# Grouped RMS norm of the SSM output: mean of squares through an all-partition fp32r matmul, replacing the per-token column, GpSimd root and transpose chain

A Trainium2 kernel in raw Bass, reviewed for correctness before it was run.

## The reference

~~~python
import jax, jax.numpy as jnp
from jax import lax
import numpy as np
D_MODEL = 2048
BATCH = 1
SEQ = 256
DEPTH = 1
SSM_EXPAND = 2
D_INNER = SSM_EXPAND * D_MODEL
SSM_HEAD_DIM = 64
SSM_HEADS = D_INNER // SSM_HEAD_DIM
SSM_GROUPS = 8
SSM_STATE = 128
SSM_CONV = 4
SSM_CHUNK = 128
SSM_GN = SSM_GROUPS * SSM_STATE
SSM_CONV_DIM = D_INNER + 2 * SSM_GN
ATTN_HEADS = 32
ATTN_KV_HEADS = 4
ATTN_HEAD_DIM = 64
ATTN_GROUP = ATTN_HEADS // ATTN_KV_HEADS
ATTN_WIDTH = ATTN_HEADS * ATTN_HEAD_DIM
KV_WIDTH = ATTN_KV_HEADS * ATTN_HEAD_DIM
WINDOW = 128
N_BRANCH = 2
D_FF = 5632
FFN_CONV = 3
NORM_EPS = 1e-5
IN_SPLITS = (D_INNER, D_INNER + SSM_CONV_DIM, D_INNER + SSM_CONV_DIM + SSM_HEADS,
             D_INNER + SSM_CONV_DIM + SSM_HEADS + ATTN_WIDTH,
             D_INNER + SSM_CONV_DIM + SSM_HEADS + ATTN_WIDTH + KV_WIDTH,
             D_INNER + SSM_CONV_DIM + SSM_HEADS + ATTN_WIDTH + 2 * KV_WIDTH)
IN_PROJ_DIM = D_INNER + SSM_CONV_DIM + SSM_HEADS + ATTN_WIDTH + 2 * KV_WIDTH + N_BRANCH * D_MODEL
kernel_name = "hybrid_ssd_swa_gated_convffn"
def rms_norm(x, w):
    xf = x.astype(jnp.float32)
    y = xf * lax.rsqrt(jnp.mean(xf * xf, axis=-1, keepdims=True) + NORM_EPS)
    return (y * w.astype(jnp.float32)).astype(x.dtype)
def causal_dwconv(x, w, b):
    k, c = w.shape
    y = lax.conv_general_dilated(x, w[:, None, :].astype(x.dtype), window_strides=(1,),
                                 padding=[(k - 1, 0)], dimension_numbers=('NWC', 'WIO', 'NWC'),
                                 feature_group_count=c)
    return y + b.astype(x.dtype)
def ssd_chunked(xh, dt, a, bm, cm):
    f32 = jnp.float32
    b, s, h, p = xh.shape
    g, n = bm.shape[-2:]
    r = h // g
    l = SSM_CHUNK
    c = s // l
    x = (xh.astype(f32) * dt[..., None]).reshape(b, c, l, g, r, p)
    ad = (dt * a).reshape(b, c, l, g, r).transpose(0, 3, 4, 1, 2)
    bc = bm.astype(f32).reshape(b, c, l, g, n)
    cc = cm.astype(f32).reshape(b, c, l, g, n)
    a_cum = jnp.cumsum(ad, axis=-1)
    causal = jnp.tril(jnp.ones((l, l), dtype=bool))
    seg = a_cum[..., :, None] - a_cum[..., None, :]
    decay = jnp.exp(jnp.where(causal, seg, -jnp.inf))
    cb = jnp.einsum('bclgn,bcsgn->bcgls', cc, bc)
    y_diag = jnp.einsum('bcgls,bgrcls,bcsgrp->bclgrp', cb, decay, x)
    decay_states = jnp.exp(a_cum[..., -1:] - a_cum)
    chunk_states = jnp.einsum('bclgn,bgrcl,bclgrp->cbgrpn', bc, decay_states, x)
    chunk_decay = jnp.exp(a_cum[..., -1]).transpose(3, 0, 1, 2)
    def step(state, inp):
        st_c, dec_c = inp
        return state * dec_c[..., None, None] + st_c, state
    init = jnp.zeros((b, g, r, p, n), f32)
    _, prev_states = lax.scan(step, init, (chunk_states, chunk_decay))
    y_off = jnp.einsum('bclgn,cbgrpn,bgrcl->bclgrp', cc, prev_states, jnp.exp(a_cum))
    return (y_diag + y_off).reshape(b, s, h, p)
def sliding_window_attention(q, k, v, sinks):
    f32 = jnp.float32
    b, s, _ = q.shape
    nb = s // WINDOW
    qb = q.reshape(b, nb, WINDOW, ATTN_KV_HEADS, ATTN_GROUP, ATTN_HEAD_DIM)
    kb = k.reshape(b, nb, WINDOW, ATTN_KV_HEADS, ATTN_HEAD_DIM)
    vb = v.reshape(b, nb, WINDOW, ATTN_KV_HEADS, ATTN_HEAD_DIM)
    shift = ((0, 0), (1, 0), (0, 0), (0, 0), (0, 0))
    kcat = jnp.concatenate([jnp.pad(kb[:, :-1], shift), kb], axis=2)
    vcat = jnp.concatenate([jnp.pad(vb[:, :-1], shift), vb], axis=2)
    scores = jnp.einsum('bnqkrd,bnjkd->bkrnqj', qb, kcat).astype(f32) * (ATTN_HEAD_DIM ** -0.5)
    qi = jnp.arange(WINDOW)[:, None]
    kj = jnp.arange(2 * WINDOW)[None, :]
    dist = (qi - kj + WINDOW)
    key_pos = jnp.arange(nb)[:, None, None] * WINDOW - WINDOW + kj[None]
    valid = (dist >= 0) & (dist < WINDOW) & (key_pos >= 0)
    slopes = jnp.exp2(-8.0 / ATTN_HEADS * jnp.arange(1, ATTN_HEADS + 1, dtype=f32))
    bias = -slopes.reshape(ATTN_KV_HEADS, ATTN_GROUP)[:, :, None, None, None] * dist.astype(f32)
    logits = jnp.where(valid, scores + bias, -jnp.inf)
    sink = sinks.astype(f32).reshape(1, ATTN_KV_HEADS, ATTN_GROUP, 1, 1, 1)
    m = jnp.maximum(jnp.max(logits, axis=-1, keepdims=True), sink)
    pexp = jnp.exp(logits - m)
    probs = pexp / (jnp.sum(pexp, axis=-1, keepdims=True) + jnp.exp(sink - m))
    out = jnp.einsum('bkrnqj,bnjkd->bnqkrd', probs.astype(v.dtype), vcat)
    return out.reshape(b, s, ATTN_WIDTH)
def token_mixer(u, w_in, ssm_conv_w, ssm_conv_b, dt_bias, a_log, d_skip, ssm_norm_w,
                attn_sinks, w_ssm_out, w_attn_out, w_o):
    f32 = jnp.float32
    b, s, _ = u.shape
    z, xbc, dt_raw, q, k, v, gate_logits = jnp.split(u @ w_in, IN_SPLITS, axis=-1)
    xbc = jax.nn.silu(causal_dwconv(xbc, ssm_conv_w, ssm_conv_b))
    xs, bm, cm = jnp.split(xbc, (D_INNER, D_INNER + SSM_GN), axis=-1)
    dt = jax.nn.softplus(dt_raw.astype(f32) + dt_bias.astype(f32))
    a = -jnp.exp(a_log.astype(f32))
    xh = xs.reshape(b, s, SSM_HEADS, SSM_HEAD_DIM)
    y = ssd_chunked(xh, dt, a, bm.reshape(b, s, SSM_GROUPS, SSM_STATE),
                    cm.reshape(b, s, SSM_GROUPS, SSM_STATE))
    y = y + d_skip.astype(f32)[:, None] * xh.astype(f32)
    gs = D_INNER // SSM_GROUPS
    y = y.reshape(b, s, SSM_GROUPS, gs) * jax.nn.silu(z.astype(f32)).reshape(b, s, SSM_GROUPS, gs)
    y = y * lax.rsqrt(jnp.mean(y * y, axis=-1, keepdims=True) + NORM_EPS)
    y = (y.reshape(b, s, D_INNER) * ssm_norm_w.astype(f32)).astype(u.dtype)
    y_ssm = y @ w_ssm_out
    y_attn = sliding_window_attention(q, k, v, attn_sinks) @ w_attn_out
    g_ssm, g_attn = jnp.split(jax.nn.sigmoid(gate_logits), N_BRANCH, axis=-1)
    return (g_ssm * y_ssm + g_attn * y_attn) @ w_o
def conv_ffn(u, w_ffn_in, ffn_conv_w, ffn_conv_b, w_ffn_out):
    gate, val = jnp.split(u @ w_ffn_in, 2, axis=-1)
    h = jax.nn.gelu(causal_dwconv(gate, ffn_conv_w, ffn_conv_b), approximate=False) * val
    return h @ w_ffn_out
def setup_inputs(seed: int = 0) -> dict:
    key = jax.random.key(seed)
    ks = jax.random.split(key, 20)
    f32 = jnp.float32
    L = DEPTH
    def nrm(k, shape, scale):
        return jax.random.normal(k, shape, f32) * scale
    dt0 = jnp.exp(jax.random.uniform(ks[5], (L, SSM_HEADS), f32, np.log(1e-3), np.log(1e-1)))
    dt_bias = dt0 + jnp.log(-jnp.expm1(-dt0))
    return {
        'x': nrm(ks[0], (BATCH, SEQ, D_MODEL), 1.0),
        'attn_norm_w': 1.0 + nrm(ks[1], (L, D_MODEL), 0.02),
        'w_in': nrm(ks[2], (L, D_MODEL, IN_PROJ_DIM), D_MODEL ** -0.5),
        'ssm_conv_w': nrm(ks[3], (L, SSM_CONV, SSM_CONV_DIM), SSM_CONV ** -0.5),
        'ssm_conv_b': nrm(ks[4], (L, SSM_CONV_DIM), 0.02),
        'dt_bias': dt_bias,
        'a_log': jnp.log(jax.random.uniform(ks[6], (L, SSM_HEADS), f32, 1.0, 16.0)),
        'd_skip': 1.0 + nrm(ks[7], (L, SSM_HEADS), 0.02),
        'ssm_norm_w': 1.0 + nrm(ks[8], (L, D_INNER), 0.02),
        'attn_sinks': nrm(ks[9], (L, ATTN_HEADS), 0.5),
        'w_ssm_out': nrm(ks[10], (L, D_INNER, D_MODEL), D_INNER ** -0.5),
        'w_attn_out': nrm(ks[11], (L, ATTN_WIDTH, D_MODEL), ATTN_WIDTH ** -0.5),
        'w_o': nrm(ks[12], (L, D_MODEL, D_MODEL), D_MODEL ** -0.5),
        'ffn_norm_w': 1.0 + nrm(ks[13], (L, D_MODEL), 0.02),
        'w_ffn_in': nrm(ks[14], (L, D_MODEL, 2 * D_FF), D_MODEL ** -0.5),
        'ffn_conv_w': nrm(ks[15], (L, FFN_CONV, D_FF), FFN_CONV ** -0.5),
        'ffn_conv_b': nrm(ks[16], (L, D_FF), 0.02),
        'w_ffn_out': nrm(ks[17], (L, D_FF, D_MODEL), D_FF ** -0.5),
        'final_norm_w': 1.0 + nrm(ks[18], (D_MODEL,), 0.02),
    }
def reference(x, attn_norm_w, w_in, ssm_conv_w, ssm_conv_b, dt_bias, a_log, d_skip, ssm_norm_w,
              attn_sinks, w_ssm_out, w_attn_out, w_o, ffn_norm_w, w_ffn_in, ffn_conv_w, ffn_conv_b,
              w_ffn_out, final_norm_w):
    h = x
    for i in range(DEPTH):
        u = rms_norm(h, attn_norm_w[i])
        h = h + token_mixer(u, w_in[i], ssm_conv_w[i], ssm_conv_b[i], dt_bias[i], a_log[i],
                            d_skip[i], ssm_norm_w[i], attn_sinks[i], w_ssm_out[i],
                            w_attn_out[i], w_o[i])
        u = rms_norm(h, ffn_norm_w[i])
        h = h + conv_ffn(u, w_ffn_in[i], ffn_conv_w[i], ffn_conv_b[i], w_ffn_out[i])
    return rms_norm(h, final_norm_w)
_drawn_inputs = setup_inputs
def setup_inputs(seed=0):
    import zlib
    import numpy as np
    out = dict(_drawn_inputs(seed))
    spreads = {}
    factors = {'attn_norm_w': 3.119,
     'ssm_conv_b': 3.874,
     'd_skip': 64.0,
     'ssm_norm_w': 5.382,
     'attn_sinks': 12.249,
     'ffn_norm_w': 3.886,
     'ffn_conv_b': 5.672,
     'final_norm_w': 8.07}
    for name, (base, spread) in spreads.items():
        noise = np.random.default_rng([zlib.crc32(name.encode()), seed]).standard_normal(out[name].shape)
        drawn = base * np.exp(spread * noise) if base else spread * noise
        out[name] = __import__('jax').numpy.asarray(drawn.astype(out[name].dtype))
    for name, factor in factors.items():
        out[name] = (out[name] * factor).astype(out[name].dtype)
    return out
~~~

## The kernel before

This version passed the check below.

Parts that the change does not touch are left out, as marked.

~~~python
from contextlib import ExitStack
import concourse.bass as bass
from concourse import mybir
F32 = mybir.dt.float32
F32R = mybir.dt.float32r
ALU = mybir.AluOpType
ACT = mybir.ActivationFunctionType
AX = mybir.AxisListType
ds = bass.ds
P = 128
SEQ = 256
TT = SEQ // P
D = 2048
KD = D // P
DI = 4096
SH, HD = 64, 64
G, NS = 8, 128
HG = SH // G
GW = DI // G
AH, KVH = 32, 4
HK = AH // KVH
FF = 5632
TAPS, FTAPS = 4, 3
EPS = 1e-5
BIG = 3.0e38
C_Z = 0
C_X = C_Z + DI
C_B = C_X + DI
C_C = C_B + G * NS
C_DT = C_C + G * NS
C_Q = C_DT + SH
C_K = C_Q + AH * HD
C_GS = C_K + 2 * KVH * HD
C_GA = C_GS + D
SLOTS = 4
SLOT = 1024
# ... lines 37 to 39 left out
U_KV = 0
U_DT = U_KV + 8
U_G, G_UN = U_DT + 1, 20
U_X, X_UN = U_G + G_UN * G, 16
U_Q, Q_UN = U_X + X_UN, 8
U_M, M_UN, M_IT = U_Q + Q_UN * (KVH - 1), 40, D // W5
U_O = U_M + M_UN * M_IT - 8
U_F, F_UN, F_IT = U_O + 32, 8, FF // W2
U_E, E_UN, E_IT = U_F + F_UN * F_IT, 2 * (FF // P) // 2, 2
UNITS = U_E + E_UN * E_IT
KF = FF // P
OUT_COLS = slice(0, 5 * D // 8), slice(5 * D // 8, D)
HEAD_TILES = 2, 4, 5, 7, 9, 11, 13, 15
J_G = 1
J_X = J_G + 5 * G // 2
J_Q = J_X + 1
J_M = J_Q + KVH - 1
J_OA, J_OB = J_M + 2 * M_IT, J_M
H_G = 1
H_X = H_G + 5 * G
H_Q = H_X + 2
H_F = H_Q + 2 * (KVH - 1)
PC = {}
# ... lines 63 to 68 left out
PW = _at
def build(nc, x, params, w_in, w_ssm, w_attn, w_o, w_fi, w_fo, fnorm, out):
# ... lines 71 to 74 left out
    with ExitStack() as ctx:
        top = (nc.sbuf_base + 511) // 512 * 512
        end = nc.sbuf_usable_end
        def place(name, shape, at, dt=F32):
            size = 4
            for s in shape[1:]:
                size *= s
            assert at + size <= end, (name, at + size, end)
            return nc.alloc_sbuf_tensor_at(name, shape, dt, offset=at), (at + size + 31) // 32 * 32
        raw, top = place("raw", [P, SLOTS, SLOT], top)
        hi, top = place("hi", [P, SLOTS, SLOT], top, F32R)
        lo, top = place("lo", [P, SLOTS, SLOT], top, F32R)
        u_at = top
        uHL, top = place("uHL", [P, KD, 2, SEQ], top, F32R)
        par, top = place("par", [P, PW], top)
        ident, top = place("ident", [P, P], top)
        neghalf, top = place("neghalf", [P, TT], top)
        inv_w, top = place("inv_w", [P, TT], top)
        ss, top = place("ss", [P, TT, 4], top)
        ssum, top = place("ssum", [P, TT], top)
        rstd, top = place("rstd", [P, TT], top)
        rstd1, top = place("rstd1", [P, TT], top)
        rb, top = place("rb", [P, TT, P], top)
        rt, top = place("rt", [P, SEQ], top)
        region = (top + 511) // 512 * 512
        KB, NA, NSM = 1024, 48, DI // P
        acts, _ = place("acts", [P, NA, SEQ], region)
        aL, _ = place("aL", [P, NA, SEQ], region, F32R)
        aHs, _ = place("aHs", [P, NSM, SEQ], region + 48 * KB, F32R)
        aHa, _ = place("aHa", [P, NA - NSM, SEQ], region + 80 * KB, F32R)
# ... lines 105 to 112 left out
        dist, a = place("dist", [P, 3 * P], a)
        nslope, a = place("nslope", [P, AH], a)
        stat, a = place("stat", [P, 4, 6, 4], a)
        assert a <= region + 96 * KB
        kdup, a = place("kdup", [P, KVH, SEQ], region + 96 * KB)
        vtok, a = place("vtok", [P, TT, KVH * HD], a)
        qT, a = place("qT", [P, 4, SEQ], a)
        pT, a = place("pT", [P, 2, 2 * 3 * P], a)
        assert a <= region + 112 * KB
        dt_hl, _ = place("dt_hl", [P, KD, 2, SH], region + 32 * KB, F32R)
        dec, a = place("dec", [P, HG, 3, P], region + 32 * KB)
        cbm, a = place("cbm", [P, 3, P], a)
        ysum, a = place("ysum", [P, SEQ], a)
        act_rows, a = place("act_rows", [SH, SEQ], a)
        assert a <= region + 48 * KB
        cv, a = place("cv", [P, 6, SEQ], region + 48 * KB)
        sv, a = place("sv", [P, 6, SEQ], a)
        szb, a = place("szb", [P, 4, SEQ], a)
        xd, a = place("xd", [P, TT, GW], a)
        rows_b, a = place("rows_b", [P, HG, TT, P], a)
        y, a = place("y", [P, 4, SEQ], a)
        assert a <= region + 80 * KB
        ysq, a = place("ysq", [P, 4, SEQ], region + 80 * KB)
        ktok, a = place("ktok", [P, TT, KVH, 2, HD], region + 80 * KB)
        dtw, a = place("dtw", [SH, 8, SEQ], a)
        assert a <= region + 92 * KB
        cs, _ = place("cs", [P, 2, SEQ], region + 112 * KB)
        disti, _ = place("disti", [P, 3 * P], region + 112 * KB, mybir.dt.int32)
        masks, a = place("masks", [P, 3, P], tail)
        triu = masks[:, 0, :]
        strict, a = place("strict", [P, P], a)
        dtt, a = place("dtt", [P, 2, TT, SH], a)
        acol, a = place("acol", [P, 3, SH], a)
        dch, a = place("dch", [P, DI // P], a)
        assert a <= region + 120 * KB
        hb, _ = place("hb", [P, 2, SEQ], region + 120 * KB)
        cum_rows = nc.dram_tensor("cum_rows", (G, HG * SEQ), F32, kind="Internal").ap()
# ... lines 150 to 161 left out
        ps = ctx.enter_context(nc.psum_tensor("ps", [P, 8, 512], F32))
        A, B, M = 0, 2, 4
        def sem(name):
            return ctx.enter_context(nc.semaphore(name))
# ... lines 166 to 176 left out
                                                         sem("dt_turned"), sem("dtt_ready"))
        cum_done, acol_ready, cum_stored = sem("cum_done"), sem("acol_ready"), sem("cum_stored")
        k_turned, kdup_ready, k_cur, v_cur = sem("k_turned"), sem("kdup_ready"), sem("k_cur"), sem("v_cur")
        q_scaled = sem("q_scaled")
        scores_done, logits_done, max_ready = sem("scores_done"), sem("logits_done"), sem("max_ready")
        exps_done, probs_ready, probs_turned, pt_ready = (sem("exps_done"), sem("probs_ready"),
                                                          sem("probs_turned"), sem("pt_ready"))
        pv_done, attn_out = sem("pv_done"), sem("attn_out")
        sv_ready, z_scaled, rows_landed, rows_used = sem("sv_ready"), sem("z_scaled"), sem("rows_landed"), sem("rows_used")
        conv_first, conv_done, sz_ready = sem("conv_first"), sem("conv_done"), sem("sz_ready")
        decay_ready, bc_done, g_ready = sem("decay_ready"), sem("bc_done"), sem("g_ready")
        y_done, y_skipped, y_gated, y_squared = sem("y_done"), sem("y_skipped"), sem("y_gated"), sem("y_squared")
        y_summed, y_meaned, y_mean_ready, y_rstd = sem("y_summed"), sem("y_meaned"), sem("y_mean_ready"), sem("y_rstd")
        y_spread, y_rt, y_kept = sem("y_spread"), sem("y_rt"), sem("y_kept")
        ah_ready, al_ready = sem("ah_ready"), sem("al_ready")
        half_kept, cs_ready = sem("second_half_kept"), sem("cs_ready")
        sgs_ready, sga_ready = sem("sgs_ready"), sem("sga_ready")
        merged, m_turned, mh_ready, ml_ready = sem("merged"), sem("m_turned"), sem("mh_ready"), sem("ml_ready")
        gs_ready, fconv_first, fconv_done, gelu_ready = (
            sem("gs_ready"), sem("fconv_first"), sem("fconv_done"), sem("gelu_ready"))
        ht_ready, hh_ready, hl_ready = sem("ht_ready"), sem("hh_ready"), sem("hl_ready")
        tile0_done = sem("tile0_done")
        y_final, out_written = (sem("y_final_vector"), sem("y_final_scalar")), sem("out_written")
        def pcol(name, i=0, n=1):
            return par[:, ds(i + PC[name], n)]
        block = ctx.enter_context(nc.Block())
        @block.sync
        def _(sp):
# ... lines 205 to 236 left out
            def group(g, d):
                for i in range(4):
                    stream(U_G + i, d, "in", 8 * (i % 2), 8, g * NS + (C_B, C_C)[i // 2], P)
                columns(U_G + 4, d, "in", g * GW + C_X, KD)
                columns(U_G + 8, d, "in", g * GW + (C_X + W2), KD)
                columns(U_G + 12, d, "in", g * GW + C_Z, KD)
            def group_end(g, d):
                columns(U_G + 16, d, "in", g * GW + (C_Z + W2), KD)
            def row_load(g):
                sp.dma_start(rows_b[:].rearrange("p h c n -> p (h c n)"),
                             cum_rows[g:g + 1, :].to_broadcast([P, HG * SEQ])).then_inc(rows_landed, 16)
            group(0, 0)
            sp.wait_ge(acol_ready, 1)
# ... lines 250 to 260 left out
            rows(U_X + 8, 0, "in", C_GS, KD)
            with sp.Fori(1, KVH) as q:
                for j in range(2):
                    columns(U_Q + 4 * j, (q - 1) * Q_UN, "in", q * (2 * W2) + (C_Q + j * W2), KD)
            def merge_block(d, n):
                rows(U_M, d, "ssm", n, DI // P)
                rows(U_M + 16, d, "in", n + C_GA, KD)
                rows(U_M + 24, d, "attn", n, KD)
            with sp.Fori(0, M_IT - 1) as m:
                merge_block(m * M_UN, m * W5)
                rows(U_M + 32, m * M_UN, "in", m * W5 + (C_GS + W5), KD)
# ... lines 272 to 276 left out
            for j in range(1, 4):
                rows(U_O + 8 * j, 0, "o", j * W5, KD)
            sp.dma_start(fw[:], fnorm.to_broadcast([P, D])).then_inc(fw_landed, 16)
            with sp.Fori(0, F_IT) as f:
                d = f * F_UN
                columns(U_F, d, "fi", f * W2, KD)
                columns(U_F + 4, d, "fi", f * W2 + FF, KD)
            with sp.Fori(0, E_IT) as e:
                for j in range(2):
                    rows(U_E + (KF // 2) * j, e * E_UN, "fo", e * (2 * W5) + j * W5, KF)
            for t in range(TT):
                for j in range(2):
                    sp.wait_ge(y_final[j], t + 1)
                    sp.dma_start(out_v[t][:, OUT_COLS[j]], yw[:, t, OUT_COLS[j]]).then_inc(out_written, 16)
            sp.wait_ge(out_written, 16 * 2 * TT)
        @block.gpsimd
        def _(po):
            po.memset(ident[:], 0.0)
            po.drain()
            po.affine_select(out=ident[:], in_=ident[:], compare_op=ALU.not_equal, fill=1.0,
                             base=0, pattern=[[-1, P]], channel_multiplier=1).then_inc(ident_ready, 1)
            po.memset(neghalf[:], -0.5)
            po.memset(inv_w[:], 1.0 / GW)
            po.memset(masks[:], 1.0)
            po.memset(strict[:], 1.0)
            for h in range(AH):
                po.memset(nslope[:, h:h + 1], -2.0 ** (-8.0 / AH * (h + 1)))
            po.iota(disti[:, 0:P], [[-1, P]], base=0, channel_multiplier=1)
            po.iota(disti[:, P:3 * P], [[-1, 2 * P]], base=P, channel_multiplier=1)
            po.drain()
            for i in (0, 2):
                po.affine_select(out=masks[:, i, :], in_=masks[:, i, :], compare_op=ALU.is_ge, fill=0.0,
                                 base=0, pattern=[[1, P]], channel_multiplier=-1)
            po.affine_select(out=strict[:], in_=strict[:], compare_op=ALU.is_ge, fill=0.0,
                             base=-1, pattern=[[-1, P]], channel_multiplier=1)
            po.tensor_copy(dist[:], disti[:])
            po.drain()
            po.affine_select(out=dist[:, 0:P], in_=dist[:, 0:P], compare_op=ALU.is_ge, fill=BIG,
                             base=0, pattern=[[-1, P]], channel_multiplier=1)
            po.affine_select(out=dist[:, P:3 * P], in_=dist[:, P:3 * P], compare_op=ALU.is_ge, fill=BIG,
                             base=P, pattern=[[-1, 2 * P]], channel_multiplier=1)
            po.drain()
            po.affine_select(out=dist[:, P:3 * P], in_=dist[:, P:3 * P], compare_op=ALU.is_ge, fill=BIG,
                             base=-1, pattern=[[1, 2 * P]], channel_multiplier=-1).then_inc(consts_ready, 1)
            def root(n, t0=0, t1=TT):
                po.wait_ge(mean_ready, n)
                po.tensor_tensor(rstd[:, t0:t1], ssum[:, t0:t1], neghalf[:, t0:t1], ALU.pow).then_inc(rstd_ready, 1)
            root(1)
            def y_root(k):
                po.wait_ge(y_mean_ready, k + 1)
                po.tensor_tensor(rstd[:], ssum[:], neghalf[:], ALU.pow).then_inc(y_rstd, 1)
            with po.Fori(0, G) as g:
                y_root(g)
            def k_static(h):
                po.tensor_copy(kcur[:], kdup[:, ds(h, 1), :].rearrange("p a n -> p (a n)")).then_inc(k_cur, 1)
            def v_static(h):
                po.tensor_copy(vcur[:], vtok[:, :, ds(h * HD, HD)]).then_inc(v_cur, 1)
            def q_scaled_in(j, pair, n):
                po.wait_ge(pair_free[pair], n)
                q = qT[:, 2 * j:2 * j + 2, :]
                po.tensor_tensor(q, q, rt[:, None, :].to_broadcast([P, 2, SEQ]), ALU.mult).then_inc(q_scaled, 1)
            po.wait_ge(kdup_ready, 1)
            k_static(0)
            v_static(0)
            q_scaled_in(0, A, J_X + 1)
            q_scaled_in(1, B, J_X + 1)
            with po.Fori(1, KVH) as h:
                q_scaled_in(0, A, h + J_Q)
                po.wait_ge(scores_done, h * 4)
# ... lines 346 to 353 left out
        def _(act):
# ... lines 355 to 397 left out
            def att_exps(h, i):
                act.wait_ge(max_ready, h * 4 + (i + 1))
                S = stat[:, i]
# ... lines 401 to 410 left out
            def att_keep(h, i):
                act.wait_ge(pv_done, h * 4 + (i + 1))
                act.activation(acts[:, ds(h * 4 + (NSM + i), 1), :].rearrange("p a n -> p (a n)"),
                               ps[:, M + 3, SEQ:2 * SEQ], ACT.Copy).then_inc(attn_out, 1)
            def att_side(h, u, older=True, newer=True):
                if u == 1 and older:
                    att_keep(h - 1, 1)
# ... lines 418 to 466 left out
            def y_squares(k):
                act.wait_ge(y_gated, k + 1)
                act.activation(ysq[:], y[:], ACT.Square).then_inc(y_squared, 1)
            def group(g, odd, it, body):
                def release(q):
# ... lines 472 to 550 left out
            def q_second(h):
                act.wait_ge(pair_free[A], h + J_Q)
                half_keep(B, h * Q_UN + U_Q)
            def q_block(h, body, older=True):
                for u in range(Q_UN):
                    hi_of(U_Q + u, h * Q_UN)
# ... lines 557 to 562 left out
            def first_head(u):
                if u == 0:
                    gate(sgs, A, U_X + X_UN, sgs_ready)
                if u == 7:
                    act.wait_ge(y_kept, G)
                att_side(0, u, older=False)
            q_block(0, first_head, older=False)
# ... lines 570 to 694 left out
            for t in range(TT):
# ... lines 696 to 699 left out
                act.activation(yw[:, t, OUT_COLS[1]], yw[:, t, OUT_COLS[1]], ACT.Copy,
                               scale=rstd[:, t:t + 1]).then_inc(y_final[1], 1)
        @block.vector
        def _(ve):
            def lo_of(s, d):
                ve.wait_ge(hi_ready, d + (s + 1))
                ve.tensor_tensor(lo[:, s % SLOTS, :], raw[:, s % SLOTS, :], hi[:, s % SLOTS, :].bitcast(F32),
                                 ALU.subtract).then_inc(lo_ready, 1)
            def mean(n, t0=0, t1=TT):
                ve.tensor_reduce(ssum[:, t0:t1, None], ss[:, t0:t1, 0:n], op=ALU.add, axis=AX.X)
                ve.drain()
                ve.tensor_scalar(ssum[:, t0:t1], ssum[:, t0:t1], 1.0 / D, EPS, ALU.mult, ALU.add).then_inc(mean_ready, 1)
            def tile_lo(name, base, k):
                ve.wait_ge(uh_ready, base + k + 1)
                ve.scalar_tensor_tensor(out=uHL[:, k, 1, :], in0=ps[:, M + k % 4, 0:SEQ], scalar=pcol(name, k),
                                        in1=uHL[:, k, 0, :].bitcast(F32), op0=ALU.mult,
                                        op1=ALU.subtract).then_inc(u_ready, 1)
            def norm_lo(name, base, panel):
                for k in range(4 * panel, 4 * panel + 4):
# ... lines 719 to 727 left out
            def spread(n):
                ve.wait_ge(rstd_ready, n)
                ve.tensor_copy(rb[:], rstd[:, :, None].to_broadcast([P, TT, P])).then_inc(rb_ready, 1)
            def take_rt(n):
                ve.wait_ge(rt_turned, n)
                ve.tensor_copy(rt[:], ps[:, M, 0:SEQ])
                ve.drain()
            def halves(dst, pair, n):
                ve.wait_ge(half_kept, n)
                ve.tensor_tensor(dst, ps[:, pair:pair + 2, 0:SEQ], hb[:], ALU.add).then_inc(pair_free[pair], 1)
            def scaled(dst, pair, n):
                halves(dst, pair, n)
# ... lines 740 to 748 left out
            ve.tensor_tensor(dt_hl[:, :, 1, :], raw[:, U_DT % SLOTS, :].rearrange("p (k n) -> p k n", n=SH),
                             dt_hl[:, :, 0, :].bitcast(F32), ALU.subtract).then_inc(lo_ready, 1)
            W = lambda i: dtw[:, i, :]
            def dt_take():
# ... lines 753 to 810 left out
            def att_logits(h, i):
                S = stat[:, i]
# ... lines 813 to 826 left out
                ve.tensor_scalar(S[:, 1, :], S[:, 4, :], -1.0, None, ALU.mult)
                ve.tensor_tensor(pairs(S[:, 2, :]), sink, pairs(S[:, 4, :]), ALU.subtract).then_inc(max_ready, 1)
            def att_probs(h, i):
                S = stat[:, i]
# ... lines 831 to 837 left out
                ve.tensor_tensor(lg[:, i, :, P:3 * P], lg[:, i, :, P:3 * P], r[:, :, 1:2].to_broadcast([P, 2, 2 * P]),
                                 ALU.mult).then_inc(probs_ready, 1)
            def att_first(h, u, older=True):
                if u in (0, 2) and older:
                    att_probs(h - 1, 2 + u // 2)
                if u in (4, 6):
                    att_probs(h, u // 2 - 2)
            def att_side(h, u, older=True):
                if u == 0 and older:
                    att_logits(h - 1, 3)
# ... lines 848 to 851 left out
            def conv_rest(n0, tiles):
                ve.wait_ge(conv_first, n0 + 2)
                for tap in range(TAPS - 1):
                    sh = TAPS - 1 - tap
                    for i, (slot, ch) in enumerate(tiles):
                        last = ve.scalar_tensor_tensor(out=cv[:, slot, sh:SEQ], in0=cs[:, i, 0:SEQ - sh],
                                                       scalar=pcol("conv_w", ch * TAPS + tap), in1=cv[:, slot, sh:SEQ],
                                                       op0=ALU.mult, op1=ALU.add)
                        if tap == TAPS - 2 and i == 1:
                            last.then_inc(conv_done, 1)
                    ve.drain()
            def gate_scaled_z(g, odd, it, j):
                scaled(szb[:, 2 * j:2 * j + 2, :], (A, B)[(5 * odd + 3 + j) % 2], g * 5 + (H_G + 4 + j)).then_inc(z_scaled, 1)
            def group(g, odd, it, body):
                for u in range(G_UN):
                    lo_of(U_G + u, g * G_UN)
                    if u == 2 and not (isinstance(g, int) and g == 0):
                        gate_scaled_z(g - 1, 1 - odd, it, 1)
                    if u in (6, 10, 14):
# ... lines 871 to 882 left out
            def bc(t):
                return t[:, :, None].to_broadcast([P, HG, HD])
            def x_turn(k, q):
                ve.wait_ge(sv_ready, k + 1)
# ... lines 887 to 897 left out
            def ssd_blocks(k, half):
                if half == 0:
                    ve.wait_ge(decay_ready, k + 1)
                d = dec[:, 4 * half:4 * half + 4].rearrange("p h c n -> p h (c n)")
                m = cbm[:].rearrange("p c n -> p (c n)")[:, None, :].to_broadcast([P, 4, 3 * P])
                ve.tensor_tensor(d, d, m, ALU.mult).then_inc(g_ready, 1)
            def ssd_skip(k):
                ve.wait_ge(y_done, k + 1)
                for i in range(4):
                    o = (i % 2) * SEQ
                    last = ve.scalar_tensor_tensor(out=y[:, i, :], in0=sv[:, i, :], scalar=dch[:, ds(k * 4 + i, 1)],
                                                   in1=ps[:, M + 1 + i // 2, o:o + SEQ], op0=ALU.mult, op1=ALU.add)
                last.then_inc(y_skipped, 1)
            def ssd_gate(k):
                ve.wait_ge(sz_ready, k + 1)
                ve.tensor_tensor(y[:], y[:], szb[:], ALU.mult).then_inc(y_gated, 1)
            def ssd_sum(k):
                ve.wait_ge(y_squared, k + 1)
                ve.tensor_reduce(ysum[:, :, None], ysq[:].rearrange("p i n -> p n i"), op=ALU.add, axis=AX.X) \
                    .then_inc(y_summed, 1)
            def ssd_mean(k):
                ve.wait_ge(y_meaned, k + 1)
                ve.tensor_scalar(ssum[:], ps[:, M + 3, SEQ:SEQ + TT], EPS, None, ALU.add).then_inc(y_mean_ready, 1)
            def ssd_spread(k):
                ve.wait_ge(y_rstd, k + 1)
                ve.tensor_copy(rb[:], rstd[:, :, None].to_broadcast([P, TT, P])).then_inc(y_spread, 1)
            def ssd_scale(k):
                ve.wait_ge(y_rt, k + 1)
                for i in range(4):
                    last = ve.scalar_tensor_tensor(out=acts[:, ds(k * 4 + i, 1), :].rearrange("p a n -> p (a n)"),
                                                   in0=y[:, i, :], scalar=pcol("ssm_norm", k * 4 + i),
                                                   in1=ps[:, M + 3, 0:SEQ], op0=ALU.mult, op1=ALU.mult)
                last.then_inc(y_kept, 1)
            STEPS = dict(inputs=6, low=8, high=9, skip=12, gate=13, sum=17, mean=19)
            def ssd_side(k, u, at=STEPS, older=True):
                if u == 0 and older:
                    ssd_spread(k - 1)
                if u == 3 and older:
                    ssd_scale(k - 1)
                if 3 <= u < 7:
                    x_turn(k, u - 3)
                if u == at["inputs"]:
                    ve.drain()
                    ssd_inputs(k)
                    ve.drain()
                if u == at["low"]:
                    ssd_blocks(k, 0)
                if u == at["high"]:
                    ssd_blocks(k, 1)
                if u == at["skip"]:
                    ssd_skip(k)
                    ve.drain()
                if u == at["gate"]:
                    ssd_gate(k)
                if u == at["sum"]:
                    ssd_sum(k)
                if u == at["mean"]:
                    ssd_mean(k)
            group(0, 0, 0, dt_side)
            group(1, 1, 0, lambda u: ssd_side(0, u, older=False))
            with ve.Fori(1, G // 2) as it:
                for odd in range(2):
                    g = it * 2 + odd
                    group(g, odd, it, lambda u: ssd_side(g - 1, u))
            LAST_STEPS = dict(inputs=6, low=7, high=8, skip=11, gate=12, sum=13, mean=15)
            for u in range(X_UN):
                lo_of(U_X + u, 0)
                if u == 2:
                    gate_scaled_z(G - 1, 1, 0, 1)
                ssd_side(G - 1, u, LAST_STEPS)
                if u == 6:
                    halves(qT[:, 0:2, :], A, H_X + 1)
                if u == 10:
                    halves(qT[:, 2:4, :], B, H_X + 2)
            ssd_spread(G - 1)
            def q_first(h, u):
                if u == 6:
                    ve.wait_ge(scores_done, h * 4 + 2)
                    halves(qT[:, 0:2, :], A, h * 2 + (H_Q + 1))
            def q_rest(h, u):
                if u == 2:
                    ve.wait_ge(scores_done, h * 4)
                    halves(qT[:, 2:4, :], B, h * 2 + H_Q)
            def branch_lo(n, dst, src, h):
                ve.wait_ge(ah_ready, n)
                ve.tensor_tensor(dst, src, h.bitcast(F32), ALU.subtract).then_inc(al_ready, 1)
            for u in range(Q_UN):
                att_first(0, u, older=False)
                lo_of(U_Q + u, 0)
                if u == 1:
                    ssd_scale(G - 1)
                q_first(0, u)
                att_side(0, u, older=False)
            with ve.Fori(1, KVH - 1) as h:
                for u in range(Q_UN):
                    att_first(h, u)
# ... lines 994 to 1006 left out
            def merge_attn(m, done):
# ... lines 1008 to 1010 left out
                ve.drain()
                ve.tensor_tensor(mraw[:, :, ds(m * W5, W5)], mraw[:, :, ds(m * W5, W5)], sga[:], ALU.add) \
                    .then_inc(merged, 1)
            for u in range(M_UN):
# ... lines 1015 to 1039 left out
            def merged_lo(i):
                ve.wait_ge(mh_ready, i + 1)
                ve.tensor_tensor(mL[:, 4 * i:4 * i + 4, :], ps[:, M:M + 4, 0:SEQ],
                                 mH[:, 4 * i:4 * i + 4, :].bitcast(F32), ALU.subtract).then_inc(ml_ready, 1)
            last = (M_IT - 1) * M_UN
            for u in range(M_UN - 8):
# ... lines 1046 to 1055 left out
            def add_panel(done, pair, j):
                ve.wait_ge(unit_used, done)
                cols = slice(j * W5, (j + 1) * W5)
                ve.tensor_tensor(h1[:, :, cols], h1[:, :, cols], ps[:, pair:pair + 2, :], ALU.add).then_inc(panel_added, 1)
            for j in range(4):
                for u in range(8):
# ... lines 1062 to 1096 left out
            def h_lo(f):
                ve.wait_ge(hh_ready, f + 1)
                ve.tensor_tensor(hL[:, ds(f * 2, 2), :], ht[:], hH[:, ds(f * 2, 2), :].bitcast(F32),
                                 ALU.subtract).then_inc(hl_ready, 1)
            for u in range(F_UN):
                if u >= SLOTS:
# ... lines 1103 to 1140 left out
            for t in range(TT):
                if t == 0:
                    ve.wait_ge(tile0_done, 1)
                else:
                    ve.wait_ge(unit_used, UNITS)
                ve.tensor_tensor(h1[:, t, cols], h1[:, t, cols], ps[:, B + t, :], ALU.add).then_inc(panel_added, 1)
                ve.drain()
                ve.tensor_tensor(yw[:, t, cols], h1[:, t, cols], fw[:, cols], ALU.mult)
# ... lines 1149 to 1154 left out
        def _(pe):
            def passes(out, w, x, start, stop):
                pe.matmul(out, w[0], x[0], start=start, stop=False)
                pe.matmul(out, w[0], x[1], start=False, stop=False)
                return pe.matmul(out, w[1], x[0], start=False, stop=stop)
            def columns(s, d, pair, k, kt0, kt, w=W2, before=None, after=None):
                pe.wait_ge(lo_ready, d + (s + 1))
                sl = s % SLOTS
                v = [t[:, sl, :].rearrange("p (k n) -> p k n", n=w) for t in (hi, lo)]
                for i in range(kt):
# ... lines 1165 to 1174 left out
                    if after:
                        after(kk)
            def rows(s, d, pair, xs, k, kt0, tiles=range(TT), before=None, after=None):
                pe.wait_ge(lo_ready, d + (s + 1))
                sl = s % SLOTS
# ... lines 1180 to 1194 left out
            U = (uHL[:, :, 0, :], uHL[:, :, 1, :])
# ... lines 1196 to 1268 left out
            def turn_probs(h, i):
# ... lines 1270 to 1272 left out
                else:
                    pe.wait_ge(y_kept, G)
                for j in range(2):
                    for c in range(3):
                        o = (3 * j + c) * P
                        last = pe.transpose(ps[:, M + 2 + o // 512, o % 512:o % 512 + P],
                                            lg[:, i, j, c * P:(c + 1) * P], ident[:])
                last.then_inc(probs_turned, 1)
            def values(h, i):
# ... lines 1282 to 1284 left out
                for j in range(2):
                    r = slice(j * HD, j * HD + HD)
                    p = pT[:, i % 2, j * 3 * P:(j + 1) * 3 * P]
                    pe.matmul(ps[r, M + 3, SEQ:2 * SEQ], vcur[:, 0, :], p[:, 0:SEQ], start=True, stop=False)
                    last = pe.matmul(ps[r, M + 3, SEQ + P:2 * SEQ], vcur[:, 1, :], p[:, SEQ:3 * P], start=False, stop=True)
                last.then_inc(pv_done, 1)
            def att_before(h, u, older=True):
                if u == 0:
                    if older:
                        values(h - 1, 2)
                    scores(h, 0)
                if u == 1 and older:
                    turn_probs(h - 1, 3)
                if u == 2:
                    if older:
                        values(h - 1, 3)
                    scores(h, 1)
# ... lines 1302 to 1311 left out
                if u == 7:
                    turn_probs(h, 2)
            def b_dot_c(k, first=False):
                pe.wait_ge(sv_ready, k + 1)
                if not first:
                    pe.wait_ge(y_skipped, k)
                pe.matmul(ps[:, M, 0:2 * P], sv[:, 4, 0:P], sv[:, 5, :], start=True, stop=True)
                pe.matmul(ps[:, M, 2 * P:3 * P], sv[:, 4, P:SEQ], sv[:, 5, P:SEQ], start=True, stop=True) \
                    .then_inc(bc_done, 1)
            def y_of(k):
                for i in range(4):
                    if i % 2 == 0:
                        pe.wait_ge(g_ready, k * 2 + (1 + i // 2))
                    for j in range(2):
                        h, r = 2 * i + j, slice(j * HD, (j + 1) * HD)
                        out, c = ps[r, M + 1 + i // 2, (i % 2) * SEQ:(i % 2 + 1) * SEQ], slice(h * HD, (h + 1) * HD)
                        pe.matmul(out, xd[:, 0, c], dec[:, h, 0:2, :].rearrange("p c n -> p (c n)"), start=True, stop=False)
                        last = pe.matmul(out[:, P:SEQ], xd[:, 1, c], dec[:, h, 2, :], start=False, stop=True)
                last.then_inc(y_done, 1)
            def mean_y(k):
                pe.wait_ge(y_summed, k + 1)
                for t in range(TT):
                    last = pe.matmul(ps[:, M + 3, SEQ + t:SEQ + t + 1], ysum[:, t * P:(t + 1) * P], inv_w[:, 0:1],
                                     start=True, stop=True)
                last.then_inc(y_meaned, 1)
            def turn_root(k):
                pe.wait_ge(y_spread, k + 1)
                for t in range(TT):
                    last = pe.transpose(ps[:, M + 3, t * P:(t + 1) * P], rb[:, t, :], ident[:])
                last.then_inc(y_rt, 1)
            def ssd_after(k, u, older=True, at=(2, 9, 16)):
                if u == 0 and older:
                    turn_root(k - 1)
                if u == at[0]:
                    b_dot_c(k, not older)
                if u == at[1]:
                    y_of(k)
                if u == at[2]:
                    mean_y(k)
            def keys_after(u):
                if u == 1:
                    turn_keys()
                if u == 9:
                    turn_dt()
                if u == 12:
# ... lines 1357 to 1370 left out
            pe.wait_ge(acol_ready, 1)
            group(1, 1, 0, lambda u: ssd_after(0, u, older=False))
            with pe.Fori(1, G // 2) as it:
                for odd in range(2):
                    g = it * 2 + odd
# ... lines 1376 to 1378 left out
                    job(pair, n)
                columns(s + u, d, pair, KD, 4 * u, 4)
            def eighth(s, d, u, pair, xs=U, k=KD):
                rows(s + u, d, pair, xs, k, 2 * u)
            for u in range(X_UN):
                if u < 8:
                    quarter(U_X + u - u % 4, 0, u % 4, (A, B)[u // 4], J_X)
                else:
                    if u == 8:
                        job(A, J_X + 1)
                    eighth(U_X + 8, 0, u - 8, A)
                ssd_after(G - 1, u, at=(2, 8, 13))
                if u == X_UN - 1:
                    turn_root(G - 1)
            for u in range(Q_UN):
                att_before(0, u, older=False)
                if u == 0:
                    pe.wait_ge(sgs_ready, TT)
                quarter(U_Q + u - u % 4, 0, u % 4, (A, B)[u // 4], J_Q)
            with pe.Fori(1, KVH - 1) as h:
                for u in range(Q_UN):
                    att_before(h, u)
                    quarter(U_Q + u - u % 4, h * Q_UN, u % 4, (A, B)[u // 4], h + J_Q)
            SSM, ATT = (aHs, aL[:, 0:NSM, :]), (aHa, aL[:, NSM:NA, :])
            def merge(d, m, u, first=False):
                if u == 0:
                    job(A, m * 2 + J_M)
                if u == 16 and first:
                    job(B, J_M)
                elif u == 16:
# ... lines 1409 to 1421 left out
            for u in range(M_UN):
# ... lines 1423 to 1432 left out
                elif 24 <= u < 32:
                    pe.wait_ge(al_ready, (u - 24) // 2 + 9)
                merge(0, 0, u, first=True)
            with pe.Fori(1, M_IT - 1) as m:
                for u in range(M_UN):
                    merge(m * M_UN, m, u)
            def turn_merged(i):
# ... lines 1440 to 1442 left out
                for k in range(4 * i, 4 * i + 4):
                    for t in range(TT):
                        last = pe.transpose(ps[:, M + k % 4, t * P:(t + 1) * P], mraw[:, t, k * P:(k + 1) * P], ident[:])
                last.then_inc(m_turned, 1)
            for u in range(M_UN - 8):
# ... lines 1448 to 1469 left out
            for u in range(F_UN):
# ... lines 1471 to 1478 left out
                columns(U_F + u, 0, (A, B)[u // 4], KD, 4 * (u % 4), 4,
                        before=(lambda kk: pe.wait_ge(u_ready, KD + kk + 1)) if u == 3 else None)
            with pe.Fori(1, F_IT) as f:
                for u in range(F_UN):
# ... lines 1483 to 1505 left out
def kernel(**inputs):
# ... lines 1507 to 1526 left out
    args = [nc.dram_tensor(n, v.shape, mybir.dt.from_np(v.dtype), kind="ExternalInput").ap() for n, v in feeds.items()]
    out = nc.dram_tensor("out", (SEQ, D), F32, kind="ExternalOutput").ap()
# ... lines 1529 to 1532 left out
~~~

## The change

The mean of y² over a group is now computed with a constant 128×128 matrix of 1/512. One matmul chain therefore leaves each token's mean on all 128 partitions, already in the layout that the scaling needs. The squares are folded from four tiles to one on VectorE and split into fp32r high and low parts, so that two fast matmuls keep fp32-like accuracy. VectorE adds EPS into an SBUF tile `y_rt`, and `ssd_scale` multiplies by that tile once its root is taken. The column mean, the broadcast into `rb` and the two PE transposes per group go away.

~~~diff
--- before.py
+++ after.py
@@ -88,9 +88,8 @@
         uHL, top = place("uHL", [P, KD, 2, SEQ], top, F32R)
         par, top = place("par", [P, PW], top)
         ident, top = place("ident", [P, P], top)
         neghalf, top = place("neghalf", [P, TT], top)
-        inv_w, top = place("inv_w", [P, TT], top)
         ss, top = place("ss", [P, TT, 4], top)
         ssum, top = place("ssum", [P, TT], top)
         rstd, top = place("rstd", [P, TT], top)
         rstd1, top = place("rstd1", [P, TT], top)
@@ -121,9 +120,9 @@
         assert a <= region + 112 * KB
         dt_hl, _ = place("dt_hl", [P, KD, 2, SH], region + 32 * KB, F32R)
         dec, a = place("dec", [P, HG, 3, P], region + 32 * KB)
         cbm, a = place("cbm", [P, 3, P], a)
-        ysum, a = place("ysum", [P, SEQ], a)
+        mean_w, a = place("mean_w", [P, P], a, F32R)
         act_rows, a = place("act_rows", [SH, SEQ], a)
         assert a <= region + 48 * KB
         cv, a = place("cv", [P, 6, SEQ], region + 48 * KB)
         sv, a = place("sv", [P, 6, SEQ], a)
@@ -132,8 +131,11 @@
         rows_b, a = place("rows_b", [P, HG, TT, P], a)
         y, a = place("y", [P, 4, SEQ], a)
         assert a <= region + 80 * KB
         ysq, a = place("ysq", [P, 4, SEQ], region + 80 * KB)
+        ymH, b = place("ymH", [P, SEQ], a, F32R)
+        ymL, b = place("ymL", [P, SEQ], b, F32R)
+        y_rt, b = place("y_rt", [P, SEQ], b)
         ktok, a = place("ktok", [P, TT, KVH, 2, HD], region + 80 * KB)
         dtw, a = place("dtw", [SH, 8, SEQ], a)
         assert a <= region + 92 * KB
         cs, _ = place("cs", [P, 2, SEQ], region + 112 * KB)
@@ -185,10 +187,10 @@
         sv_ready, z_scaled, rows_landed, rows_used = sem("sv_ready"), sem("z_scaled"), sem("rows_landed"), sem("rows_used")
         conv_first, conv_done, sz_ready = sem("conv_first"), sem("conv_done"), sem("sz_ready")
         decay_ready, bc_done, g_ready = sem("decay_ready"), sem("bc_done"), sem("g_ready")
         y_done, y_skipped, y_gated, y_squared = sem("y_done"), sem("y_skipped"), sem("y_gated"), sem("y_squared")
-        y_summed, y_meaned, y_mean_ready, y_rstd = sem("y_summed"), sem("y_meaned"), sem("y_mean_ready"), sem("y_rstd")
-        y_spread, y_rt, y_kept = sem("y_spread"), sem("y_rt"), sem("y_kept")
+        y_summed, y_meaned, y_mean_ready = sem("y_summed"), sem("y_meaned"), sem("y_mean_ready")
+        y_rooted, y_kept = sem("y_rooted"), sem("y_kept")
         ah_ready, al_ready = sem("ah_ready"), sem("al_ready")
         half_kept, cs_ready = sem("second_half_kept"), sem("cs_ready")
         sgs_ready, sga_ready = sem("sgs_ready"), sem("sga_ready")
         merged, m_turned, mh_ready, ml_ready = sem("merged"), sem("m_turned"), sem("mh_ready"), sem("ml_ready")
@@ -295,9 +297,9 @@
             po.drain()
             po.affine_select(out=ident[:], in_=ident[:], compare_op=ALU.not_equal, fill=1.0,
                              base=0, pattern=[[-1, P]], channel_multiplier=1).then_inc(ident_ready, 1)
             po.memset(neghalf[:], -0.5)
-            po.memset(inv_w[:], 1.0 / GW)
+            po.memset(mean_w[:].bitcast(F32), 1.0 / GW)
             po.memset(masks[:], 1.0)
             po.memset(strict[:], 1.0)
             for h in range(AH):
                 po.memset(nslope[:, h:h + 1], -2.0 ** (-8.0 / AH * (h + 1)))
@@ -321,13 +323,8 @@
             def root(n, t0=0, t1=TT):
                 po.wait_ge(mean_ready, n)
                 po.tensor_tensor(rstd[:, t0:t1], ssum[:, t0:t1], neghalf[:, t0:t1], ALU.pow).then_inc(rstd_ready, 1)
             root(1)
-            def y_root(k):
-                po.wait_ge(y_mean_ready, k + 1)
-                po.tensor_tensor(rstd[:], ssum[:], neghalf[:], ALU.pow).then_inc(y_rstd, 1)
-            with po.Fori(0, G) as g:
-                y_root(g)
             def k_static(h):
                 po.tensor_copy(kcur[:], kdup[:, ds(h, 1), :].rearrange("p a n -> p (a n)")).then_inc(k_cur, 1)
             def v_static(h):
                 po.tensor_copy(vcur[:], vtok[:, :, ds(h * HD, HD)]).then_inc(v_cur, 1)
@@ -912,27 +909,27 @@
                 ve.wait_ge(sz_ready, k + 1)
                 ve.tensor_tensor(y[:], y[:], szb[:], ALU.mult).then_inc(y_gated, 1)
             def ssd_sum(k):
                 ve.wait_ge(y_squared, k + 1)
-                ve.tensor_reduce(ysum[:, :, None], ysq[:].rearrange("p i n -> p n i"), op=ALU.add, axis=AX.X) \
-                    .then_inc(y_summed, 1)
-            def ssd_mean(k):
+                ve.tensor_tensor(ysq[:, 0:2, :], ysq[:, 0:2, :], ysq[:, 2:4, :], ALU.add)
+                ve.drain()
+                ve.tensor_tensor(ysq[:, 2, :], ysq[:, 0, :], ysq[:, 1, :], ALU.add)
+                ve.drain()
+                ve.tensor_copy(ymH[:], ysq[:, 2, :])
+                ve.drain()
+                ve.tensor_tensor(ymL[:], ysq[:, 2, :], ymH[:].bitcast(F32), ALU.subtract).then_inc(y_summed, 1)
+            def ssd_root(k):
                 ve.wait_ge(y_meaned, k + 1)
-                ve.tensor_scalar(ssum[:], ps[:, M + 3, SEQ:SEQ + TT], EPS, None, ALU.add).then_inc(y_mean_ready, 1)
-            def ssd_spread(k):
-                ve.wait_ge(y_rstd, k + 1)
-                ve.tensor_copy(rb[:], rstd[:, :, None].to_broadcast([P, TT, P])).then_inc(y_spread, 1)
+                ve.tensor_scalar(y_rt[:], ps[:, M + 3, 0:SEQ], EPS, None, ALU.add).then_inc(y_mean_ready, 1)
             def ssd_scale(k):
-                ve.wait_ge(y_rt, k + 1)
+                ve.wait_ge(y_rooted, k + 1)
                 for i in range(4):
                     last = ve.scalar_tensor_tensor(out=acts[:, ds(k * 4 + i, 1), :].rearrange("p a n -> p (a n)"),
                                                    in0=y[:, i, :], scalar=pcol("ssm_norm", k * 4 + i),
-                                                   in1=ps[:, M + 3, 0:SEQ], op0=ALU.mult, op1=ALU.mult)
+                                                   in1=y_rt[:], op0=ALU.mult, op1=ALU.mult)
                 last.then_inc(y_kept, 1)
             STEPS = dict(inputs=6, low=8, high=9, skip=12, gate=13, sum=17, mean=19)
             def ssd_side(k, u, at=STEPS, older=True):
-                if u == 0 and older:
-                    ssd_spread(k - 1)
                 if u == 3 and older:
                     ssd_scale(k - 1)
                 if 3 <= u < 7:
                     x_turn(k, u - 3)
@@ -951,9 +948,9 @@
                     ssd_gate(k)
                 if u == at["sum"]:
                     ssd_sum(k)
                 if u == at["mean"]:
-                    ssd_mean(k)
+                    ssd_root(k)
             group(0, 0, 0, dt_side)
             group(1, 1, 0, lambda u: ssd_side(0, u, older=False))
             with ve.Fori(1, G // 2) as it:
                 for odd in range(2):
@@ -968,9 +965,8 @@
                 if u == 6:
                     halves(qT[:, 0:2, :], A, H_X + 1)
                 if u == 10:
                     halves(qT[:, 2:4, :], B, H_X + 2)
-            ssd_spread(G - 1)
             def q_first(h, u):
                 if u == 6:
                     ve.wait_ge(scores_done, h * 4 + 2)
                     halves(qT[:, 0:2, :], A, h * 2 + (H_Q + 1))
@@ -1329,20 +1325,11 @@
                         last = pe.matmul(out[:, P:SEQ], xd[:, 1, c], dec[:, h, 2, :], start=False, stop=True)
                 last.then_inc(y_done, 1)
             def mean_y(k):
                 pe.wait_ge(y_summed, k + 1)
-                for t in range(TT):
-                    last = pe.matmul(ps[:, M + 3, SEQ + t:SEQ + t + 1], ysum[:, t * P:(t + 1) * P], inv_w[:, 0:1],
-                                     start=True, stop=True)
-                last.then_inc(y_meaned, 1)
-            def turn_root(k):
-                pe.wait_ge(y_spread, k + 1)
-                for t in range(TT):
-                    last = pe.transpose(ps[:, M + 3, t * P:(t + 1) * P], rb[:, t, :], ident[:])
-                last.then_inc(y_rt, 1)
+                pe.matmul(ps[:, M + 3, 0:SEQ], mean_w[:], ymH[:], start=True, stop=False)
+                pe.matmul(ps[:, M + 3, 0:SEQ], mean_w[:], ymL[:], start=False, stop=True).then_inc(y_meaned, 1)
             def ssd_after(k, u, older=True, at=(2, 9, 16)):
-                if u == 0 and older:
-                    turn_root(k - 1)
                 if u == at[0]:
                     b_dot_c(k, not older)
                 if u == at[1]:
                     y_of(k)
@@ -1387,10 +1374,8 @@
                     if u == 8:
                         job(A, J_X + 1)
                     eighth(U_X + 8, 0, u - 8, A)
                 ssd_after(G - 1, u, at=(2, 8, 13))
-                if u == X_UN - 1:
-                    turn_root(G - 1)
             for u in range(Q_UN):
                 att_before(0, u, older=False)
                 if u == 0:
                     pe.wait_ge(sgs_ready, TT)
~~~

## The check

The check is the build for the chip, then a run in the instruction-level simulator with its race detector on. The run must end, and the outputs must be finite and agree with the reference within bounds. The ways it can end:

A. it passes
B. a data race: two accesses to the same memory (SBUF, PSUM or DRAM) that nothing orders, a PSUM bank conflict among them
C. a semaphore race: a wait that different increments can meet, or an increment or clear that is not ordered with a wait and can change what the wait sees
D. deadlock or hang: instructions wait on each other for ever, whether the build finds the cycle, the simulator stops, or the run times out
E. NaN or inf turns up in an output or on the way
F. wrong values: finite, but they differ from the reference by more than the check allows
G. a read of memory that was never written or still holds another tile's data, or an access out of bounds
H. the build refuses the kernel: no space, an operand or instruction that the hardware rules do not allow, or a check of the builder such as low-precision accumulation
I. the chip stops the program with an error

## The review, before the run

**Semaphores of the new chain, by producer and consumer.**
- `y_squared`: ScalarE's `y_squares` increments it, and `ssd_sum` waits for k+1. Unchanged.
- `y_summed`: one increment per k, on the `ymL` subtract. `mean_y` waits for k+1. Balanced.
- `y_meaned`: one increment per k, on the second matmul. `ssd_root` waits for k+1. Balanced.
- `y_mean_ready`: `ssd_root` increments it once per k. Its only visible waiter was GpSimd's `y_root`, which the change deletes together with `with po.Fori(0, G) as g:`. Nothing waits for it now.
- `y_rooted`: created by `sem("y_rooted")` and waited for by `ve.wait_ge(y_rooted, k + 1)` in `ssd_scale`. No `.then_inc(y_rooted, 1)` appears anywhere in the change.

**Could the increment sit in code that is left out?** The name did not exist before, so unchanged code cannot use it. The hunk offsets agree. The GpSimd hunk (321→323) removes five lines, giving −3, and the next hunk starts at 912→909. Nothing changed in between, and that span holds the whole ScalarE block. The offsets −3, −4 and −13 of the later hunks are all explained by lines shown. No engine takes the power −0.5 of `y_rt`, and no engine raises `y_rooted`.

**Where it stops.** `group(1, 1, 0, ...)` passes `older=False`, so `ssd_scale` is first reached in the Fori at it=1, odd=0, g=2, u=3, as `ssd_scale(0)`. VectorE waits there for `y_rooted >= 1` while the value stays 0. It issues no more `lo_of`, so PE stops on `lo_ready` at the next unit. The four stream slots are then no longer released, and ScalarE and the sync queue stop behind them. `y_kept` never rises, so attention cannot proceed and the output is never stored.

**Checked and found safe or plausible.**
- `mean_w` lies at region+45.5 KB for 512 B, after `dec` (12 KB) and `cbm` (1.5 KB). `act_rows` then ends at 47 KB, under the 48 KB assert. `dt_hl` ends at 40 KB. Attention reaches that place in `acts` only at tile 45 (head 3), after the SSM part.
- `mean_w` is filled before the GpSimd drains that precede `consts_ready`, in the same place in the stream as `inv_w` was. A left-out early buffer over that address cannot be excluded.
- `ymH`, `ymL` and `y_rt` take 84–87 KB, over the first three rows of `dtw`. `dtw` serves the dt work of group 0, and the first write here comes at u=17 of group 1.
- Reuse of `ymH`/`ymL`: VectorE has passed `y_meaned` for k before it writes k+1. `ysq` is folded before `y_gated` for k+1 lets ScalarE overwrite it.
- Same-engine hazards: `ve.drain()` separates each fold, copy and subtract.
- PSUM: the output is 256 columns of bank M+3, with `start=True` then accumulate over the same columns. `y_of` uses M+1 and M+2.
- Numerics: 1/512 is a power of two, and 4×128 = GW. The high/low split is the one used elsewhere.
- The memset through `mean_w[:].bitcast(F32)` feeds an fp32r operand without an fp32r-typed write. A builder rule might object.
- GpSimd now reaches `k_static(0)` and `v_static(0)` earlier, behind `kdup_ready` alone. The order against `vtok` rests on code not shown.

**Least trusted place:** the handoff from `ssd_root` to `ssd_scale`. It lacks both the root and the increment. Without the wait the values would be wrong, but the wait comes first.

Chances: A 1%, B 4%, C 1%, D 85%, E 1%, F 1%, G 1%, H 5%, I 1%.

Forecast: D

## The result

The version deadlocked.

~~~text
DeadlockException: Deadlock detected!
simulate(): machine quiescent with 39 timeline(s) still parked — deadlock:
  core 0 I-13130: parked on SemWait { wait: SyncWait { sync_type: semaphore, id: 173, ant_name: Some("cs_ready"), wait_mode: sem_ge_reg, wait_value: None, wait_reg: Some("Activation_tmp_2124") }, receive_overhead_ns: 4 }
  core 0 I-13202: parked on SemWait { wait: SyncWait { sync_type: semaphore, id: 168, ant_name: Some("y_rooted"), wait_mode: sem_ge_reg, wait_value: None, wait_reg: Some("DVE_tmp_4590") }, receive_overhead_ns: 11 }
  core 0 I-1530: parked on SemWait { wait: SyncWait { sync_type: semaphore, id: 107, ant_name: Some("pair_a_free"), wait_mode: sem_ge_imm, wait_value: Some(22), wait_reg: None }, receive_overhead_ns: 35 }
  core 0 I-1532: parked on DeviceAcquire { device: Engine { engine: Pool, component: WAIT_STAGE }, role: OTHER, parts: DeviceParts { mask: 65535, mode: 0 } }
  core 0 I-1534: parked on DeviceAcquire { device: Engine { engine: Pool, component: WAIT_STAGE }, role: OTHER, parts: DeviceParts { mask: 65535, mode: 0 } }
  core 0 I-247: parked on SemWait { wait: SyncWait { sync_type: semaphore, id: 105, ant_name: Some("lo_ready"), wait_mode: sem_ge_imm, wait_value: Some(54), wait_reg: None }, receive_overhead_ns: 0 }
  core 0 I-7827: parked on DeviceAcquire { device: Engine { engine: PE, component: WAIT_STAGE }, role: OTHER, parts: DeviceParts { mask: 65535, mode: 0 } }
  core 0 I-7827: parked on SemWait { wait: SyncWait { sync_type: semaphore, id: 105, ant_name: Some("lo_ready"), wait_mode: sem_ge_reg, wait_value: None, wait_reg: Some("PE_tmp_7824") }, receive_overhead_ns: 29 }
  core 0 I-7828: parked on DeviceAcquire { device: Engine { engine: PE, component: WAIT_STAGE }, role: OTHER, parts: DeviceParts { mask: 65535, mode: 0 } }
  core 0 I-7829: parked on DeviceAcquire { device: Engine { engine: PE, component: WAIT_STAGE }, role: OTHER, parts: DeviceParts { mask: 65535, mode: 0 } }
  core 0 I-7830: parked on DeviceAcquire { device: Engine { engine: PE, component: WAIT_STAGE }, role: OTHER, parts: DeviceParts { mask: 65535, mode: 0 } }
  core 0 I-7831: parked on DeviceAcquire { device: Engine { engine: PE, component: WAIT_STAGE }, role: OTHER, parts: DeviceParts { mask: 65535, mode: 0 } }
  core 0 I-7832: parked on DeviceAcquire { device: Engine { engine: PE, component: WAIT_STAGE }, role: OTHER, parts: DeviceParts { mask: 65535, mode: 0 } }
  core 0 I-7833: parked on DeviceAcquire { device: Engine { engine: PE, component: WAIT_STAGE }, role: OTHER, parts: DeviceParts { mask: 65535, mode: 0 } }
[cut]
~~~

## The repair

A later version passed the same check. Against the failing version:

~~~diff
--- before.py
+++ after.py
@@ -318,18 +318,23 @@
             po.affine_select(out=dist[:, P:3 * P], in_=dist[:, P:3 * P], compare_op=ALU.is_ge, fill=BIG,
                              base=P, pattern=[[-1, 2 * P]], channel_multiplier=1)
             po.drain()
             po.affine_select(out=dist[:, P:3 * P], in_=dist[:, P:3 * P], compare_op=ALU.is_ge, fill=BIG,
                              base=-1, pattern=[[1, 2 * P]], channel_multiplier=-1).then_inc(consts_ready, 1)
             def root(n, t0=0, t1=TT):
                 po.wait_ge(mean_ready, n)
                 po.tensor_tensor(rstd[:, t0:t1], ssum[:, t0:t1], neghalf[:, t0:t1], ALU.pow).then_inc(rstd_ready, 1)
             root(1)
+            def y_root(k):
+                po.wait_ge(y_mean_ready, k + 1)
+                po.tensor_tensor(y_rt[:], y_rt[:], neghalf[:, 0:1].to_broadcast([P, SEQ]), ALU.pow).then_inc(y_rooted, 1)
+            with po.Fori(0, G) as g:
+                y_root(g)
             def k_static(h):
                 po.tensor_copy(kcur[:], kdup[:, ds(h, 1), :].rearrange("p a n -> p (a n)")).then_inc(k_cur, 1)
             def v_static(h):
                 po.tensor_copy(vcur[:], vtok[:, :, ds(h * HD, HD)]).then_inc(v_cur, 1)
             def q_scaled_in(j, pair, n):
                 po.wait_ge(pair_free[pair], n)
                 q = qT[:, 2 * j:2 * j + 2, :]
                 po.tensor_tensor(q, q, rt[:, None, :].to_broadcast([P, 2, SEQ]), ALU.mult).then_inc(q_scaled, 1)
             po.wait_ge(kdup_ready, 1)
~~~

## Why

**The fault.** The change renames the last handoff of the norm and deletes the engine step that served it. The old GpSimd code waited for `y_mean_ready`, took the power −0.5 and raised `y_rstd`:

`po.tensor_tensor(rstd[:], ssum[:], neghalf[:], ALU.pow).then_inc(y_rstd, 1)`

`y_root` and its loop `with po.Fori(0, G) as g:` are removed, and nothing replaces them. The new VectorE code still needs that step. `ssd_root` only adds EPS into `y_rt` and raises `y_mean_ready`. `ssd_scale` then opens with `ve.wait_ge(y_rooted, k + 1)`. The semaphore `y_rooted` is new, and no `.then_inc(y_rooted, 1)` exists in the version that failed.

**Order of events.** On VectorE, group 1 runs with `older=False`, so it skips `ssd_scale`. In the loop at `it=1`, `odd=0`, `g` is 2 and the body calls `ssd_side(1, u)`. At `u == 3` that calls `ssd_scale(0)`, which waits for `y_rooted` to reach 1 while it stays at 0. This is the parked line naming `y_rooted` with register `DVE_tmp_4590`.

The counts agree. At that point `lo_of(U_G + 3, 2 * G_UN)` has handled unit 9 + 3 + 40 = 52, so `lo_ready` stands at 53. The tool shows a wait for `lo_ready` at 54, the very next increment.

The other waits follow in code order:
- PE is parked on `lo_ready` through a register of its own, behind VectorE's missing `lo_of`.
- GpSimd, with no root loop left, has run on to `q_scaled_in(0, A, J_X + 1)`. `J_X` is 1 + 5·8//2 = 21, so it waits for 22, which is the `pair_a_free` line. VectorE's `halves` raises that semaphore, and VectorE has stopped.
- ScalarE is parked on `cs_ready`.

There is no ring of engines holding each other at the start of this. One wait has no producer, and the rest starve behind it.

**The repair.** Its single hunk puts `y_root` and `with po.Fori(0, G) as g:` back on GpSimd, before `k_static`. The new body computes `y_rt` to the power −0.5 in place and ends in `.then_inc(y_rooted, 1)`.

The counts now balance. `ssd_root` raises `y_mean_ready` for k = 0 in group 1, for 1 to 6 in the loop and for 7 beside the X units. That is 8 increments for 8 waits of `y_root`. `ssd_scale` runs for 0 to 5 in the loop, 6 beside the X units and 7 in the first Q block, against 8 increments of `y_rooted`.

This is a cure, not a silencing. It supplies both the missing signal and the missing arithmetic. Raising `y_rooted` straight from `ssd_root` would end the hang but scale by mean + EPS instead of its inverse root (not run). No line of the repair is unrelated.

Since the repair touches nothing else, its pass also covers the rest of the change: the matrix `mean_w`, the fold and split into `ymH` and `ymL`, the overlay on `dtw` and the bitcast memset.

**Not settled.** The lines that raise `cs_ready` are not shown. The engine of the instruction waiting for 54 is not named, and the list of 39 timelines is cut.

## On a chip

It would hang on a chip as well, because a semaphore that no instruction raises never meets its wait whatever runs the program. This rests on the code, and on the Trainium skill's "Debugging Trainium Hangs", which lists unsatisfiable semaphore waits among the usual causes of a hang. Such a run would end in an execution timeout (not run).

## The review in hindsight

The review was right in letter and cause. The deciding step was to list every semaphore of the new chain with its producer and consumer, which left `y_rooted` with a wait and no increment.

It then closed the obvious escape, that the increment might sit in lines left out. The name was new, and the diff has no hunk, and its offsets show no shift, between the GpSimd hunk and the VectorE hunk. It also placed the stop at g=2, u=3, which the wait for `lo_ready` at 54 bears out.

One detail of the aftermath was not exact. The review says "The four stream slots are then no longer released, and ScalarE and the sync queue stop behind them". The tool shows ScalarE parked on `cs_ready`, not on a stream wait. The review also did not say where GpSimd would come to rest. `J_X + 1` = 22 on `pair_free[A]` could have been counted out beforehand. Neither point touches the forecast.

## What to carry to other kernels

When a change moves one step of a cross-engine chain, write down for each semaphore the line that raises it and the line that waits, and look for a name that appears on one side only. Here a semaphore raised with no waiter (`y_mean_ready`) and a semaphore waited for with no producer (`y_rooted`) stood on either side of the deleted step. Check too that the arithmetic of the deleted step still happens somewhere, since restoring only the signal would leave it out.
